# A change to a kernel

A Trainium2 kernel in raw Bass. Each change is traced through the code before it is run; then its result is given, and at the end why.

## The inputs

From the reference program:

~~~python
D_MODEL = 1024
BATCH = 1
SEQ = 128
DEPTH = 2
DEC_BATCH = 1
DEC_SEQ = 512
PAST_LEN = 128
GRID_W = 64
N_MIXERS = 2
N_DA = (DEPTH + 1) // 2
N_MLA = DEPTH // 2
DA_HEADS = 8
DA_HEAD_DIM = 64
DA_V_DIM = 2 * DA_HEAD_DIM
MLA_HEADS = 16
MLA_Q_LORA = 512
MLA_KV_LORA = 256
MLA_NOPE = 64
MLA_ROPE = 32
MLA_QK_DIM = MLA_NOPE + MLA_ROPE
MLA_V_DIM = 64
PEER_HEADS = 8
PEER_N_KEYS = 128
PEER_N_EXPERTS = PEER_N_KEYS * PEER_N_KEYS
PEER_KEY_DIM = 256
PEER_HALF = PEER_KEY_DIM // 2
PEER_TOPK = 16
Q_BLOCK = 128
TOK_BLOCK = 128
ROPE_BASE = 10000.0
EPS = 1e-6
kernel_name = "hybrid_diffattn_mla_peer_prefix_dit_step"
~~~

The reference program's inputs, by name, type and shape:

~~~text
x_prompt: float32 [1, 128, 1024]
x_sample: float32 [1, 512, 1024]
cache_da_k: float32 [1, 1, 128, 16, 64]
cache_da_v: float32 [1, 1, 128, 8, 128]
cache_mla_ckv: float32 [1, 1, 128, 256]
cache_mla_kpe: float32 [1, 1, 128, 32]
c: float32 [1, 1024]
c_ctx: float32 [1024]
norm1: float32 [2, 1024]
norm2: float32 [2, 1024]
ada_w: float32 [2, 1024, 6144]
ada_b: float32 [2, 6144]
da_wq: float32 [1, 1024, 1024]
da_wk: float32 [1, 1024, 1024]
da_wv: float32 [1, 1024, 1024]
da_wo: float32 [1, 1024, 1024]
da_q_norm: float32 [1, 64]
da_k_norm: float32 [1, 64]
da_lq1: float32 [1, 64]
da_lk1: float32 [1, 64]
da_lq2: float32 [1, 64]
da_lk2: float32 [1, 64]
da_subln: float32 [1, 128]
mla_wdq: float32 [1, 1024, 512]
mla_qa_norm: float32 [1, 512]
mla_wuq: float32 [1, 512, 1536]
mla_wdkv: float32 [1, 1024, 288]
mla_kv_norm: float32 [1, 256]
mla_wukv: float32 [1, 256, 2048]
mla_q_norm: float32 [1, 96]
mla_k_norm: float32 [1, 96]
mla_wo: float32 [1, 1024, 1024]
peer_wq: float32 [2, 1024, 2048]
peer_keys: float32 [2, 8, 2, 128, 128]
peer_u: float32 [2, 16384, 1024]
peer_v: float32 [2, 16384, 1024]
~~~

## The kernel

This version passes the check below. Parts that the changes do not touch are left out, as marked.

~~~python
from contextlib import ExitStack
import numpy as np
import concourse.bass as bass
from concourse import mybir
F32 = mybir.dt.float32
F32R = mybir.dt.float32r
U32 = mybir.dt.uint32
ALU = mybir.AluOpType
ACT = mybir.ActivationFunctionType
AX = mybir.AxisListType.X
P = 128
D = 1024
DC = D // P
TS, TP, TC = 512, 128, 128
T = TS + TP
TK = T + TC
SEG = ((0, 0, TS), (1, TS, T))
EPS = 1e-6
HDA, DDA, VDA = 8, 64, 128
HM, DN, DR, DV = 16, 64, 32, 64
DQ = DN + DR
GH = HM // 2
QL, KL = 512, 256
HP, NK, TOPK = 8, 128, 16
HC = 2 * HP
NE = 2
NG = 2 * NE
# ... lines 28 to 33 stand in the diff
J_WQ, J_WK, J_WV, J_WO0 = 24, 26, 28, 30
# ... lines 35 to 41 stand in the diff
        if name not in sems:
            sems[name] = es.enter_context(nc.semaphore(name))
        return sems[name]
    def sb(stack, name, shape, dt=F32):
        return stack.enter_context(nc.sbuf_tensor(name, shape, dt))
    xT = sb(es, "xT", [P, DC, T])
    hT = sb(es, "hT", [P, DC, T])
    mod = sb(es, "mod", [P, 2, 48, 2])
    ada_b = sb(es, "ada_b", [P, 2, 48])
    c_in = sb(es, "c_in", [P, DC, 2])
# ... lines 52 to 62 stand in the diff
    ring = sb(es, "ring", [P, SLOTS, 4096])
    ps = es.enter_context(nc.psum_tensor("ps", [P, 8, 512], F32))
    ones, ident, rot_da, rot_mla, place = (consts[:, k, :] for k in range(5))
    def bank2(b, n=T, p=P):
        return ps[0:p, b:b + 2, :].rearrange("p a n -> p (a n)")[:, 0:n]
# ... lines 68 to 71 left out
    def chunk_in(e, j):
        e.wait_ge(sem(f"chunk_in{j % SLOTS}"), 16 * (j // SLOTS + 1))
    def load_chunk(sp, ring, j, read):
# ... lines 75 to 81 stand in the diff
                for name, t in (("c_in", c_in), ("norms", norms), ("gains", gains), ("lam_in", lam_in),
                                ("consts", consts), ("ada_b", ada_b), ("ind", ind), ("iota", iota), ("xT", xT)):
                    sp.dma_start(t[:], inp[name]).then_inc(sem("inputs_in"), 16)
                sp.dma_start(indT[:], inp["indT"]).then_inc(sem("inputs_in"), 16)
                for j in range(SLOTS):
                    sp.dma_start(ring[:, j, :], inp["wts"][j]).then_inc(sem(f"chunk_in{j}"), 16)
                with sp.Fori(1, 24 // SLOTS) as i:
                    for s in range(SLOTS):
                        sp.wait_ge(sem("ada_mm"), i * SLOTS + (s - SLOTS + 1))
                        src = inp["wts"][bass.ds(i * SLOTS + s, 1)].rearrange("a p n -> p (a n)")
# ... lines 92 to 112 left out
            def _(act):
                act.wait_ge(sem("inputs_in"), 160)
                act.activation(c_silu[:], c_in[:], ACT.Silu).then_inc(sem("silu"), 1)
                act.wait_ge(sem("mod_v"), 4)
                act.activation(lam[:, 0:2], lam[:, 0:2], ACT.Exp).then_inc(sem("silu"), 1)
                with act.Fori(0, 24 // SLOTS) as i:
                    for s in range(SLOTS):
                        act.wait_ge(sem("ada_mm"), i * SLOTS + (s + 1))
                        act.copy(rows[:, bass.ds((i * SLOTS + s) * 512, 512)], ps[0:2, s, :])\
                           .then_inc(sem("ada_row"), 1)
# ... lines 123 to 148 left out
    def norm(l, half, sq):
        n = f"norm{l}{half}_"
        with nc.Block() as block:
            @block.scalar
            def _(act):
                for k in range(DC):
                    act.activation(sq[:, k, :], xT[:, k, :], ACT.Square).then_inc(sem(n + "sq"), 1)
                act.wait_ge(sem(n + "mm"), 1)
                act.activation(sq[:, 0, :], bank2(0), ACT.Sqrt, bias=eps[:], scale=1.0 / D).then_inc(sem(n + "sd"), 1)
                for k in range(DC):
                    for c, a, b in SEG:
                        act.wait_ge(sem(n + "v"), 1 + 2 * k + c + 1)
                        act.activation(hT[:, k, a:b], hT[:, k, a:b], ACT.Identity,
                                       bias=mod[:, l, 24 * half + k, c:c + 1])
            @block.tensor
            def _(pe):
                for k in range(DC):
                    pe.wait_ge(sem(n + "sq"), k + 1)
                    mm = product(pe, bank2(0), ones, sq[:, k, :], k == 0, k == DC - 1)
                mm.then_inc(sem(n + "mm"), 1)
            @block.vector
            def _(v):
                v.wait_ge(sem(n + "sd"), 1)
                v.reciprocal(sq[:, 1, :], sq[:, 0, :]).then_inc(sem(n + "v"), 1)
                v.wait_ge(sem(n + "v"), 1)
                for k in range(DC):
                    for c, a, b in SEG:
# ... lines 176 to 182 stand in the diff
            def _(sp):
                sp.dma_start(cos[:], inp["cos_da"]).then_inc(sem("da_in"), 16)
                sp.dma_start(sin[:], inp["sin_da"]).then_inc(sem("da_in"), 16)
                sp.dma_start(V[:, 5, :], inp["cache_v"]).then_inc(sem("da_in"), 16)
                sp.dma_start(kT[:, :, T:TK], inp["cache_k"]).then_inc(sem("da_in"), 16)
# ... lines 188 to 283 left out
    def diff_attention(qT, kT, V, oT, pr, pT):
# ... lines 285 to 288 left out
        with nc.Block() as block:
# ... lines 290 to 350 left out
            def _(act):
# ... lines 352 to 361 left out
                def copies(w):
# ... lines 363 to 367 left out
                    act.copy(pT[:, w % 2, 0:n], bank2(4, n)).then_inc(sem("da_pT"), 1)
                def results(w):
                    hd, qb = items[w]
                    act.wait_ge(sem("da_pv"), w + 1)
                    act.copy(oT[:, hd, qb * P:(qb + 1) * P], ps[:, 6 + w % 2, 0:P]).then_inc(sem("da_o"), 1)
                for w in range(len(items) + 2):
                    if w < len(items):
                        exps(w)
                    if 1 <= w <= len(items):
# ... lines 377 to 383 stand in the diff
                for h in range(HDA):
                    if h >= 2:
                        act.wait_ge(sem("sub_mm"), h - 1)
                    act.activation(scr[:, 1 + h % 2, :], oT[:, h, :], ACT.Square).then_inc(sem("sub_sq"), 1)
                act.wait_ge(sem("sub_mm"), HDA)
                act.activation(scr[0:16, 0, :], bank2(0, T, 16), ACT.Sqrt, bias=eps[0:16], scale=1.0 / VDA)\
                   .then_inc(sem("sub_sd"), 1)
# ... lines 391 to 403 left out
            def _(v):
                v.wait_ge(sem("sub_sd"), 1)
                v.reciprocal(scr[0:16, 3, :], scr[0:16, 0, :]).then_inc(sem("sub_v"), 1)
                for h in range(HDA):
                    v.wait_ge(sem("sub_bc"), h + 1)
                    v.scalar_tensor_tensor(oT[:, h, :], oT[:, h, :], gains[:, 2:3], bank2(2 + 2 * (h % 3)),
                                           ALU.mult, ALU.mult).then_inc(sem("sub_v"), 1)
# ... lines 411 to 414 left out
            def _(sp):
                read = {j0 + c: (sem(n + "mm"), 4 * (c + 1)) for c in range(2)}
                for j in nxt:
                    load_chunk(sp, ring, j, read)
# ... lines 419 to 430 left out
                    mm.then_inc(sem(n + "mm"), 1)
            @block.vector
            def _(v):
                for nb in range(DC):
                    v.wait_ge(sem(n + "mm"), nb + 1)
                    for c, a, b in SEG:
                        v.scalar_tensor_tensor(xT[:, nb, a:b], bank2(2 * (nb % 4))[:, a:b], mod[:, l, 16 + nb, c:c + 1],
                                               xT[:, nb, a:b], ALU.mult, ALU.add).then_inc(sem(n + "v"), 1)
    def mla_compress(ring, cqT, ckvT, kpeT, cos, sin, scr):
        parts = [("q", nb) for nb in range(4)] + [("kv", nb) for nb in range(3)]
        with nc.Block() as block:
            @block.sync
            def _(sp):
                sp.dma_start(cos[:], inp["cos_mla"]).then_inc(sem("mla_in"), 16)
                sp.dma_start(sin[:], inp["sin_mla"]).then_inc(sem("mla_in"), 16)
                sp.dma_start(ckvT[:, :, T:TK], inp["cache_ckv"]).then_inc(sem("mla_in"), 16)
                sp.dma_start(kpeT[:, T:TK], inp["cache_kpe"]).then_inc(sem("mla_in"), 16)
# ... lines 448 to 450 left out
                load_chunk(sp, ring, J_GROUP + 2, read)
                sp.wait_ge(sem("cmp_v"), 2 + 4 + 2)
                sp.dma_start(outs["ckv"], ckvT[:, :, TS:T]).then_inc(sem("stored"), 16)
# ... lines 454 to 460 stand in the diff
                    which, nb = parts[i]
                    pe.wait_ge(sem("cmp_a"), 2 * (i + 1))
                    product(pe, bank2(4 if which == "q" else 6), ones, scr[:, 1 + i % 2, :], nb == 0,
# ... lines 464 to 479 left out
            def _(act):
                for i, (which, nb) in enumerate(parts):
                    act.wait_ge(sem("cmp_mm"), i + 1)
                    src = bank2(2 * (i % 2))
# ... lines 484 to 494 left out
                act.activation(scr[:, 3, :], bank2(6), ACT.Sqrt, bias=eps[:], scale=1.0 / KL).then_inc(sem("cmp_sd"), 1)
            @block.vector
            def _(v):
                s = sem("cmp_v")
                v.wait_ge(sem("cmp_sd"), 2)
                v.reciprocal(scr[:, 0, :], scr[:, 0, :]).then_inc(s, 1)
                v.reciprocal(scr[:, 3, :], scr[:, 3, :]).then_inc(s, 1)
                v.wait_ge(s, 2)
                for nb in range(2):
# ... lines 504 to 510 stand in the diff
        wk = ring[:, jk % SLOTS, 0:2 * GH * DQ].rearrange("p (c n) -> p c n", c=2)
        wv = ring[:, jk % SLOTS, 2 * GH * DQ:2 * GH * (DQ + DV)].rearrange("p (c n) -> p c n", c=2)
        items = [(0, h) for h in range(GH)] + [(1, h) for h in range(GH)]
        cols = (T, TK)
        with nc.Block() as block:
            @block.sync
            def _(sp):
                if g == 0:
                    load_chunk(sp, ring, J_GROUP + 3, {J_GROUP: (sem(n + "mm"), GH)})
                else:
                    load_chunk(sp, ring, J_WO1, {})
                    load_chunk(sp, ring, J_WO1 + 1, {J_GROUP + 2: (sem(n + "mm"), GH)})
# ... lines 523 to 528 left out
                            h == 0, h == GH - 1).then_inc(sem(n + "sq"), 1)
# ... lines 530 to 542 left out
                    mm.then_inc(sem(n + "mm"), 1)
# ... lines 544 to 568 left out
                    act.wait_ge(sem(n + "mm"), i + 1)
# ... lines 570 to 572 left out
                        act.wait_ge(sem(n + "sq"), i - 1)
# ... lines 574 to 576 left out
                    act.wait_ge(sem(n + "sq"), 8 * (which + 1))
# ... lines 578 to 603 left out
    def mla_attention(g, qT, kT, V, oT, pr, pT):
        items = [(h, qb) for h in range(GH) for qb in range(TB)]
        scale = DQ ** -0.5
        n_ = "ma_"
# ... lines 608 to 610 left out
        with nc.Block() as block:
# ... lines 612 to 674 left out
            def _(act):
# ... lines 676 to 696 left out
                for w in range(len(items) + 2):
                    if w < len(items):
                        exps(w)
                    if 1 <= w <= len(items):
# ... lines 701 to 707 stand in the diff
        idxf = top[:, 1]
        fs = top[:, 2, 0:HP]
        posu = pos[:, 1, 0:HP]
        pi, pj = top[:, 3, 0:HP], top[:, 3, HP:HC]
        sel = top[:, 4:6, 0:HP]
        PER = 5 * HC + 2 + 5 * HP + 2 + 2 + 1 + 6 + 3 + 1
        with nc.Block() as block:
            @block.sync
            def _(sp):
                chunk_in(sp, J_PQ[l])
                sp.dma_start(w3[:], inp["wts"][J_PQ[l] + 3]).then_inc(sem(f"chunk_in{J_PQ[l] % SLOTS}"), 16)
                sp.dma_start(keysT[:], inp["keysT"][l]).then_inc(sem("keys_in"), 16)
# ... lines 720 to 739 left out
                        pe.wait_ge(sem(n_ + "sc"), tb)
# ... lines 741 to 762 left out
                        act.wait_ge(sem(n_ + "free"), tb)
                    act.copy(sc[:].rearrange("p h n -> p (h n)"), ps[:, 0:4, :].rearrange("p a n -> p (a n)"))\
                       .then_inc(sem(n_ + "sc"), 1)
# ... lines 766 to 770 left out
            def _(v):
                s = sem(n_ + "v")
                with v.Fori(0, TB) as tb:
# ... lines 774 to 777 left out
                    v.wait_ge(sem(n_ + "sc"), tb + 1)
# ... lines 779 to 848 left out
                    v.tensor_reduce(small[:, HP:2 * HP], fs, AX, ALU.add).then_inc(s, 1)
                    k += 1
                    done(k)
                    v.reciprocal(small[:, 2 * HP:3 * HP], small[:, HP:2 * HP]).then_inc(s, 1)
                    k += 1
                    done(k)
                    v.tensor_tensor(fs, fs, small[:, 2 * HP:3 * HP].unsqueeze(2).to_broadcast([P, HP, 16]), ALU.mult)\
                     .then_inc(s, 1)
                    k += 1
# ... lines 858 to 863 stand in the diff
                    v.wait_ge(sem(n_ + "free"), tb + 1)
# ... lines 865 to 871 stand in the diff
                body(i, False)
        with nc.Block() as block:
            @block.vector
            def _(v):
                def step(i, first):
                    for q in range(4):
                        if not (first and q < 2):
                            v.wait_ge(sem(n_ + "mm"), i * 4 + (q - 1))
                        v.tensor_copy(now[:, q % 2], selT[:, :, bass.ds(i * (4 * SUB) + q * SUB, SUB)])\
                         .then_inc(sem(n_ + "now"), 1)
                        v.wait_ge(sem(n_ + "now"), i * 4 + (q + 1))
                        v.tensor_tensor(one1[:, q % 2], now[:, q % 2, 0, :].unsqueeze(2).to_broadcast([P, SUB, P]),
                                        iota[:].unsqueeze(1).to_broadcast([P, SUB, P]), ALU.is_equal)\
                         .then_inc(sem(n_ + "one1"), 1)
# ... lines 886 to 888 left out
                             .then_inc(sem(n_ + "one2"), 1)
                each(v, step)
            @block.tensor
            def _(pe):
                def step(i, first):
                    for q in range(4):
                        b = 4 * (q % 2)
                        pe.wait_ge(sem(n_ + "one1"), i * 4 + (q + 1))
                        pe.wait_ge(sem(n_ + "one2"), i * (4 * SUB) + (q + 1) * SUB)
# ... lines 898 to 902 left out
                        mm.then_inc(sem(n_ + "mm"), 1)
                each(pe, step)
            @block.scalar
            def _(act):
                def step(i, first):
                    for q in range(4):
                        b = 4 * (q % 2)
                        act.wait_ge(sem(n_ + "mm"), i * 4 + (q + 1))
                        if q % 2 == 0 and not first:
                            act.wait_ge(sem(n_ + f"out{q // 2}"), i * 16)
                        src = ps[:, b:b + 4, :].rearrange("p b (t n) -> p (b t) n", t=4)\
                            .rearrange("p t (g k) -> p t g k", k=NG)
                        dst = stage[:, q // 2, :, (q % 2) * SUB:(q % 2 + 1) * SUB, :].rearrange("p g t k -> p t g k")
                        act.copy(dst, src).then_inc(sem(n_ + "g"), 1)
# ... lines 917 to 922 stand in the diff
                        dst = g_dram[:, :, bass.ds(i * (2 * BT) + q * BT, BT), :].rearrange("g p t k -> p g (t k)")
# ... lines 924 to 1145 stand in the diff
                norm(1, 0, sb(s2, "sq_mla", [P, DC, T]))
            cqT = sb(st, "cqT", [P, 4, T])
            ckvT = sb(st, "ckvT", [P, 2, TK])
            kpeT = sb(st, "kpeT", [DR, TK])
            cos, sin = sb(st, "cos_mla", [P, TK]), sb(st, "sin_mla", [P, TK])
            with ExitStack() as s2:
                mla_compress(ring, cqT, ckvT, kpeT, cos, sin, sb(s2, "scr_c", [P, 4, T]))
            qT, kT = sb(st, "qTm", [P, GH, T]), sb(st, "kTm", [P, GH, TK])
# ... lines 1154 to 1160 stand in the diff
            out_product(1, ring, hT, J_WO1, range(J_PQ[1], J_PQ[1] + 3))
        expert_layer(1)
        with nc.Block() as block:
            @block.sync
            def _(sp):
                sp.dma_start(outs["y"], xT[:]).then_inc(sem("stored"), 16)
                sp.wait_ge(sem("stored"), 80)
LAM_INIT = 0.8 - 0.6 * float(np.exp(-0.3 * 0))
OUTS = {"y": (P, DC, T), "da_k": (P, HDA, TP), "da_v": (TP, HDA * VDA), "ckv": (P, 2, TP), "kpe": (DR, TP)}
def rope_tables():
# ... lines 1171 to 1174 left out
    for rows, width, first, d in ((64, T, 0, 64), (DQ, TK, DN, DR)):
        cos, sin = np.ones((rows, width), f), np.zeros((rows, width), f)
        h = d // 2
        inv = (f(1.0) / (f(10000.0) ** (np.arange(0, h, 2, dtype=f) / f(h)))).astype(f)
        for j in range(d):
            pos = row if j < h else col
# ... lines 1181 to 1183 left out
    (c0, s0), (c1, s1) = out
    pad = lambda a: np.concatenate([a, np.zeros((P - DQ, TK), f)])
    return np.tile(c0, (2, 1)), np.tile(s0, (2, 1)), pad(c1), pad(s1)
def turn(first, d, n=P):
# ... lines 1188 to 1196 left out
def chunked(w, cols=512):
    K, N = w.shape
    a = np.asarray(w).reshape(K // P, P, N // cols, cols).transpose(2, 1, 0, 3).reshape(N // cols, P, (K // P) * cols)
    return np.pad(a, ((0, 0), (0, 0), (0, 4096 - a.shape[2])))
def kernel(**inputs):
# ... lines 1202 to 1229 left out
    indT = np.zeros((16, 2, 8, P), f)
# ... lines 1231 to 1243 left out
    sent = {
# ... lines 1245 to 1256 left out
        "cache_k": a["cache_da_k"][0, 0].reshape(TC, HDA, P).transpose(2, 1, 0),
        "cache_v": a["cache_da_v"][0, 0].reshape(TC, HDA * VDA),
        "cache_ckv": a["cache_mla_ckv"][0, 0].T.reshape(2, P, TC).transpose(1, 0, 2),
# ... lines 1260 to 1266 stand in the diff
    nc = bacc.Bacc("TRN2", target_bir_lowering=False, num_devices=1)
# ... lines 1268 to 1275 stand in the diff
            r["out_da_k"].transpose(2, 1, 0).reshape(1, 1, TP, 2 * HDA, DDA),
            r["out_da_v"].reshape(1, 1, TP, HDA, VDA),
            r["out_ckv"].transpose(2, 1, 0).reshape(1, 1, TP, KL),
            r["out_kpe"].T.reshape(1, 1, TP, DR))
~~~

## The check

Each version is built for the chip and then run in the instruction-level simulator with its race detector on. The run must end, and the outputs must be finite and agree with the reference within bounds. A version can fail by a data race, a semaphore race, a deadlock, NaN or inf, wrong values, a read of memory that it has not written, or a refusal by the build. The simulator fills memory that was never written with NaN and refuses most reads of bytes that still belong to an earlier tile.

## Change 1, to the kernel above

~~~diff
--- before.py
+++ after.py
@@ -28,6 +28,9 @@
 GROUPS = NK // NG
 TB = T // P
 BT = 32
+TD = 3 * P
+GB = (3, 4)
+GSLOTS = 6
 NEG = -3.0e38
 SLOTS = 3
 J_ADA = (0, 12)
@@ -35,7 +38,7 @@
 J_PQ = (32, 44)
 J_WDQ, J_WDKV, J_GROUP, J_WO1 = 36, 37, 38, 42
 N_CHUNKS = 48
-def mixed(nc, cst, inp, outs, g_dram):
+def mixed(nc, cst, inp, outs, g_dram, x_dram):
     es = ExitStack()
     sems = {}
     def sem(name):
@@ -52,11 +55,9 @@
     c_silu = sb(es, "c_silu", [P, DC, 2])
     norms = sb(es, "norms", [P, 4, DC])
     gains = sb(es, "gains", [P, 16])
-    lam_in = sb(es, "lam_in", [P, 4, DDA])
     lam = sb(es, "lam", [P, 8])
     consts = sb(es, "consts", [P, 5, P])
     ind = sb(es, "ind", [P, 3, 8, 16])
-    indT = sb(es, "indT", [16, 2, 8, P])
     iota = sb(es, "iota", [P, P])
     eps = sb(es, "eps", [P, 1])
     small = sb(es, "small", [P, 64])
@@ -75,7 +76,7 @@
         if j - SLOTS in read:
             sp.wait_ge(*read[j - SLOTS])
         sp.dma_start(ring[:, j % SLOTS, :], inp["wts"][j]).then_inc(sem(f"chunk_in{j % SLOTS}"), 16)
-    def modulation(ring, rows):
+    def modulation(ring, rows, lam_in, indT):
         with nc.Block() as block:
             @block.sync
             def _(sp):
@@ -176,7 +177,7 @@
                         v.scalar_tensor_tensor(hT[:, k, a:b], xT[:, k, a:b],
                                                mod[:, l, 24 * half + 8 + k, c:c + 1], sq[:, 1, a:b],
                                                ALU.mult, ALU.mult).then_inc(sem(n + "v"), 1)
-    def diff_qkv(ring, qT, kT, V, cos, sin, scr):
+    def diff_qkv(ring, indT, qT, kT, V, cos, sin, scr):
         rs = scr[:, 0, :]
         with nc.Block() as block:
             @block.sync
@@ -377,7 +378,7 @@
                         copies(w - 1)
                     if w >= 2:
                         results(w - 2)
-    def diff_subnorm(oT, scr):
+    def diff_subnorm(indT, oT, scr):
         with nc.Block() as block:
             @block.scalar
             def _(act):
@@ -454,7 +455,7 @@
                 sp.wait_ge(sem("cmp_a"), 2 * 6 + 1)
                 sp.dma_start(outs["kpe"], kpeT[:, TS:T]).then_inc(sem("stored"), 16)
                 sp.wait_ge(sem("stored"), 64)
-                sp.wait_ge(sem("mla_in"), 64)
+                sp.wait_ge(sem("mla_in"), 80)
             @block.tensor
             def _(pe):
                 def squares(i):
@@ -504,7 +505,7 @@
                     v.tensor_tensor(ckvT[:, nb, 0:T], ckvT[:, nb, 0:T], scr[:, 3, :], ALU.mult).then_inc(s, 1)
                 for nb in range(4):
                     v.tensor_tensor(cqT[:, nb, :], cqT[:, nb, :], scr[:, 0, :], ALU.mult).then_inc(s, 1)
-    def mla_heads(g, ring, cqT, ckvT, kpeT, qT, kT, V, cos, sin, scr, xk):
+    def mla_heads(g, ring, indT, cqT, ckvT, kpeT, qT, kT, V, cos, sin, scr, xk):
         n = f"mh{g}_"
         jq, jk = J_GROUP + 2 * g, J_GROUP + 2 * g + 1
         wq = ring[:, jq % SLOTS, :].rearrange("p (c n) -> p c n", c=4)
@@ -701,7 +702,7 @@
                         copies(w - 1)
                     if w >= 2:
                         results(w - 2)
-    def expert_choice(l, w3, pqT, keysT, selT, sc, s2, cand, c2, top, eq, pos):
+    def expert_choice(l, w3, pqT, keysT, selT, rows, gates, sc, s2, cand, c2, top, eq, pos):
         n_ = f"ch{l}_"
         vals = top[:, 0]
         idxu = pos[:, 0]
@@ -858,6 +859,9 @@
                     assert k == PER - 1, (k, PER)
                     done(k)
                     v.tensor_copy(small[:, 60:61], small[:, 0:1]).then_inc(s, 1)
+                    v.scalar_tensor_tensor(rows[:, bass.ds(tb * P, P)], sel[:, 0].rearrange("p h k -> p (h k)"), float(NK),
+                                           sel[:, 1].rearrange("p h k -> p (h k)"), ALU.mult, ALU.add)
+                    v.tensor_copy(gates[:, bass.ds(tb * P, P)], fs.rearrange("p h k -> p (h k)"))
                     v.wait_ge(sem(n_ + "t"), tb + 1)
                     v.tensor_copy(selT[:, :, bass.ds(tb * P, P)], ps[:, 4, 0:3 * P].rearrange("p (k t) -> p k t", k=3))\
                      .then_inc(sem(n_ + "free"), 1)
@@ -865,7 +869,7 @@
     def gate_matrix(l, selT, now, one1, one2, stage):
         n_ = f"gm{l}_"
         SUB = 16
-        STEPS = T // (4 * SUB)
+        STEPS = TD // (4 * SUB)
         def each(e, body):
             body(0, True)
             with e.Fori(1, STEPS) as i:
@@ -917,6 +921,7 @@
                 each(act, step)
             @block.sync
             def _(sp):
+                sp.dma_start(x_dram, xT[:]).then_inc(sem("x_away"), 16)
                 with sp.Fori(0, STEPS) as i:
                     for q in range(2):
                         sp.wait_ge(sem(n_ + "g"), i * 4 + 2 * (q + 1))
@@ -924,222 +929,263 @@
                         sp.dma_start(dst, stage[:, q].rearrange("p g t k -> p g (t k)")).then_inc(sem(n_ + f"out{q}"), 16)
                 for q in range(2):
                     sp.wait_ge(sem(n_ + f"out{q}"), 16 * STEPS)
-    def experts(l, G, Wf, Us, Vs, Ws, hs):
-        n_ = f"ex{l}_"
-        HT = T // 2
+                sp.wait_ge(sem("x_away"), 16 * (l + 1))
+    def experts(l, rows, gates, hs, ht, Us, Vs, Gt, rawu, rawv, Ws, gbuf, act4):
+        n_ = "ex_"
         N = P // NE
-        Y = hT
-        Ur = ring[:, 0, 0:NE * D].rearrange("p (k c n) -> p k c n", k=NE, c=DC)
-        Vr = ring[:, 0, NE * D:2 * NE * D].rearrange("p (k d) -> p k d", k=NE)
-        def halves(b):
-            return ps[:, b:b + 2, 0:HT]
-        def loads(sp, i, first=False):
-            for s in range(2):
-                if not (first and s == 0):
-                    sp.wait_ge(sem(n_ + "ul"), i * (2 * NE) + s * NE)
-                src = inp["u"][l, bass.ds(i * 2 + s, 1)].rearrange("a p k -> p (a k)")
-                sp.dma_start(Ur.rearrange("p k c n -> p (k c n)"), src).then_inc(sem(n_ + "u_in"), 16)
-                if s == 0:
-                    if not first:
-                        sp.wait_ge(sem(n_ + "wg"), i * (4 * NE))
-                    src = g_dram[bass.ds(i, 1)].rearrange("a p t k -> p (a t k)")
-                    sp.dma_start(G[:].rearrange("p t k -> p (t k)"), src).then_inc(sem(n_ + "g_in"), 16)
-                if not (first and s == 0):
-                    sp.wait_ge(sem(n_ + "vl"), i * (2 * NE) + s * NE)
-                src = inp["v"][l, :, bass.ds(i * 2 + s, 1)].rearrange("p a k -> p (a k)")
-                sp.dma_start(Vr.rearrange("p k d -> p (k d)"), src).then_inc(sem(n_ + "v_in"), 16)
+        NI = 2 * P
+        flat = hT[:].rearrange("p k n -> p (k n)")
+        Yg = [flat[:, k * D:(k + 1) * D] for k in range(2)]
+        Yb = [flat[:, k * D:(k + 1) * D] for k in range(2, 4)]
+        free = xT[:].rearrange("p k n -> p (k n)")
+        slots = [free[:, 0:2 * D], free[:, 2 * D:4 * D]] + [gbuf[:, k, :] for k in range(GSLOTS - 2)]
+        Wf = ring[:, 2, 2 * TD * NG:2 * TD * NG + NE * TD].rearrange("p (k t) -> p k t", k=NE)
+        Yd = [x[:, :, :].rearrange("p k n -> p (k n)")[:, 0:D] for x in (rawu, rawv)] + [ring[:, 2, 0:D]]
+        def up_bank(k):
+            return ps[:, 6 + k, 0:TD]
         with nc.Block() as block:
             @block.sync
             def _(sp):
-                loads(sp, 0, True)
-                with sp.Fori(1, N // 2) as i:
-                    loads(sp, i)
+                for i in range(N):
+                    s = i % 2
+                    if i >= 2:
+                        sp.wait_ge(sem(n_ + "ul"), NE * (i - 1))
+                    sp.dma_start(rawu[:, s, :], inp["u"][l, i]).then_inc(sem(n_ + f"u_in{s}"), 16)
+                    if i % 2 == 0:
+                        g = i // 2
+                        if g >= 2:
+                            sp.wait_ge(sem(n_ + "wg"), 2 * NE * (g - 1))
+                        sp.dma_start(Gt[:, g % 2, :, :].rearrange("p t k -> p (t k)"),
+                                     g_dram[g].rearrange("p t k -> p (t k)")).then_inc(sem(n_ + f"g_in{g % 2}"), 16)
+                    if i >= 2:
+                        sp.wait_ge(sem(n_ + "vl"), NE * (i - 1))
+                    sp.dma_start(rawv[:, s, :], inp["v"][l, i]).then_inc(sem(n_ + f"v_in{s}"), 16)
+                sp.wait_ge(sem(n_ + "acc"), NI)
+                sp.dma_start(xT[:], x_dram).then_inc(sem("x_back"), 16)
+            @block.gpsimd
+            def _(pool):
+                for m in range(NI):
+                    b, j = divmod(m, P)
+                    if m >= GSLOTS:
+                        pool.wait_ge(sem(n_ + "acc"), m - GSLOTS + 1)
+                    c = GB[b] * P + j
+                    pool.indirect_dma_start(out=slots[m % GSLOTS], out_offset=None, in_=inp[f"uv{l}"],
+                                            in_offset=bass.IndirectOffsetOnAxis(ap=rows[:, c:c + 1], axis=0))\
+                        .then_inc(sem(n_ + f"row_in{m % GSLOTS}"), 16)
             @block.tensor
             def _(pe):
-                def split_product(out, at_l, at_r, first, last):
-                    for n, (x, y) in enumerate(((0, 0), (0, 1), (1, 0))):
-                        for hf in range(2):
-                            mm = pe.matmul(out[:, hf], at_l(x), at_r(y, hf), start=first and n == 0, stop=last and n == 2)
-                    return mm
-                def up(i, s, first=False):
+                def up(i):
                     for k in range(NE):
-                        pe.wait_ge(sem(n_ + "ul"), i * (2 * NE) + (s * NE + k + 1))
-                        if not first:
-                            pe.wait_ge(sem(n_ + "gelu"), i * (2 * NE) + (s * NE + k - 1))
+                        pe.wait_ge(sem(n_ + "ul"), NE * i + k + 1)
+                        if i >= 1:
+                            pe.wait_ge(sem(n_ + "gelu"), NE * (i - 1) + k + 1)
                         for dc in range(DC):
-                            mm = split_product(halves(2 * k), lambda x: Us[x][:, k, dc, :],
-                                               lambda y, hf: hs[y][:, dc, hf * HT:(hf + 1) * HT], dc == 0, dc == DC - 1)
+                            for x, y in ((0, 0), (0, 1), (1, 0)):
+                                mm = pe.matmul(up_bank(k), Us[x][:, k, dc * P:(dc + 1) * P], hs[y][:, dc, :],
+                                               start=dc == 0 and x + y == 0, stop=dc == DC - 1 and x == 1)
                         mm.then_inc(sem(n_ + "a"), 1)
-                def down(i, s, first=False):
-                    pe.wait_ge(sem(n_ + "wl"), i * (2 * NE) + (s + 1) * NE)
-                    pe.wait_ge(sem(n_ + "vl"), i * (2 * NE) + (s + 1) * NE)
-                    for db in range(DC):
-                        if not (first and db < 2):
-                            pe.wait_ge(sem(n_ + "yv"), i * (2 * DC) + (s * DC + db - 1))
-                        for k in range(NE):
-                            mm = split_product(halves(4 + 2 * (db % 2)), lambda x: Vs[x][:, k, db * P:(db + 1) * P],
-                                               lambda y, hf: Ws[s % 2][y][:, k, hf * HT:(hf + 1) * HT], k == 0, k == NE - 1)
+                def down(i):
+                    for k in range(NE):
+                        pe.wait_ge(sem(n_ + "wl"), NE * i + k + 1)
+                        pe.wait_ge(sem(n_ + "vl"), NE * i + k + 1)
+                        for x, y in ((0, 0), (1, 0), (0, 1)):
+                            for tb in range(3):
+                                for half in range(2):
+                                    mm = pe.matmul(ps[:, 2 * tb + half, :], Ws[i % 2][x][:, k, tb * P:(tb + 1) * P],
+                                                   Vs[y][:, k, half * 512:(half + 1) * 512],
+                                                   start=i == 0 and k == 0 and x + y == 0,
+                                                   stop=i == N - 1 and k == NE - 1 and y == 1)
                         mm.then_inc(sem(n_ + "y"), 1)
+                for b in range(2):
+                    for dc in range(DC):
+                        mm = pe.transpose(ps[:, 2 * b + dc // 4, (dc % 4) * P:(dc % 4 + 1) * P],
+                                          hT[:, dc, GB[b] * P:(GB[b] + 1) * P], ident)
+                    mm.then_inc(sem(n_ + "ht"), 1)
                 pe.wait_ge(sem(n_ + "hl"), 1)
-                up(0, 0, True)
-                up(0, 1)
-                down(0, 0, True)
-                with pe.Fori(1, N // 2) as i:
-                    up(i, 0)
-                    down(i, -1)
-                    up(i, 1)
-                    down(i, 0)
-                down(N // 2, -1)
+                pe.wait_ge(sem(n_ + "htc"), 2)
+                up(0)
+                for i in range(N):
+                    if i + 1 < N:
+                        up(i + 1)
+                    down(i)
+                for tb in range(3):
+                    pe.wait_ge(sem(n_ + "yc"), tb + 1)
+                for b in range(2):
+                    pe.wait_ge(sem(n_ + "ysum"), b + 1)
+                for dc in range(DC):
+                    if dc >= 4:
+                        pe.wait_ge(sem(n_ + "x"), 2 * (dc - 3))
+                    out = bank2(2 * (dc % 4))
+                    for tb in range(TB):
+                        src = (Yd[tb] if tb < 3 else Yb[tb - 3])[:, dc * P:(dc + 1) * P]
+                        mm = pe.transpose(out[:, tb * P:(tb + 1) * P], src, ident)
+                    mm.then_inc(sem(n_ + "yt"), 1)
             @block.scalar
             def _(act):
-                def round_u(i, s, first=False):
+                def round_u(i, k):
+                    if k == 0:
+                        act.wait_ge(sem(n_ + f"u_in{i % 2}"), 16 * (i // 2 + 1))
+                    if i >= 1:
+                        act.wait_ge(sem(n_ + "a"), NE * (i - 1) + k + 1)
+                    act.copy(Us[0][:, k, :], rawu[:, i % 2, k * D:(k + 1) * D]).then_inc(sem(n_ + "uh"), 1)
+                def round_v(i, k):
+                    if k == 0:
+                        act.wait_ge(sem(n_ + f"v_in{i % 2}"), 16 * (i // 2 + 1))
+                    if i >= 1:
+                        act.wait_ge(sem(n_ + "y"), NE * (i - 1) + k + 1)
+                    act.copy(Vs[0][:, k, :], rawv[:, i % 2, k * D:(k + 1) * D]).then_inc(sem(n_ + "vh"), 1)
+                def gelu(i, k):
+                    act.wait_ge(sem(n_ + "a"), NE * i + k + 1)
+                    if i >= 1:
+                        act.wait_ge(sem(n_ + "wl"), NE * (i - 1) + k + 1)
+                    act.activation(Wf[:, k, :], up_bank(k), ACT.Gelu_apprx_tanh).then_inc(sem(n_ + "gelu"), 1)
+                def round_w(i, k):
+                    act.wait_ge(sem(n_ + "wg"), NE * i + k + 1)
+                    if i >= 2:
+                        act.wait_ge(sem(n_ + "y"), NE * (i - 2) + k + 1)
+                    act.copy(Ws[i % 2][0][:, k, :], Wf[:, k, :]).then_inc(sem(n_ + "wh"), 1)
+                def row_gelu(n):
+                    act.wait_ge(sem(n_ + "dot"), 2 * (n + 1))
+                    act.activation(act4[:, n % 2, 0:2], act4[:, n % 2, 0:2], ACT.Gelu_apprx_tanh)\
+                       .then_inc(sem(n_ + "rg"), 1)
+                act.copy(hs[0][:], hT[:, :, 0:TD]).then_inc(sem(n_ + "hh"), 1)
+                for b in range(2):
+                    act.wait_ge(sem(n_ + "ht"), b + 1)
+                    act.copy(ht[:, b, :], ps[:, 2 * b:2 * b + 2, :].rearrange("p a n -> p (a n)")).then_inc(sem(n_ + "htc"), 1)
+                for k in range(NE):
+                    round_u(0, k)
+                for i in range(N):
                     for k in range(NE):
-                        if k == 0:
-                            act.wait_ge(sem(n_ + "u_in"), i * 32 + 16 * (s + 1))
-                        if not first:
-                            act.wait_ge(sem(n_ + "a"), i * (2 * NE) + ((s - 1) * NE + k + 1))
-                        act.copy(Us[0][:, k], Ur[:, k]).then_inc(sem(n_ + "uh"), 1)
-                def round_v(i, s, first=False):
-                    act.wait_ge(sem(n_ + "v_in"), i * 32 + 16 * (s + 1))
-                    if not first:
-                        act.wait_ge(sem(n_ + "y"), i * (2 * DC) + s * DC)
-                    act.copy(Vs[0][:], Vr).then_inc(sem(n_ + "vh"), 1)
-                def gelus(i, s, first=False):
+                        row_gelu(2 * i + k)
+                        gelu(i, k)
+                        if i + 1 < N:
+                            round_u(i + 1, k)
+                        round_w(i, k)
                     for k in range(NE):
-                        act.wait_ge(sem(n_ + "a"), i * (2 * NE) + (s * NE + k + 1))
-                        if not first:
-                            act.wait_ge(sem(n_ + "wl"), i * (2 * NE) + ((s - 1) * NE + k + 1))
-                        act.activation(Wf[:, k, :].rearrange("p (a n) -> p a n", a=2), halves(2 * k),
-                                       ACT.Gelu_apprx_tanh).then_inc(sem(n_ + "gelu"), 1)
-                act.copy(hs[0][:], hT[:]).then_inc(sem(n_ + "hh"), 1)
-                round_u(0, 0, True)
-                round_v(0, 0, True)
-                gelus(0, 0, True)
-                round_u(0, 1)
-                gelus(0, 1)
-                with act.Fori(1, N // 2) as i:
-                    round_u(i, 0)
-                    round_v(i, -1)
-                    gelus(i, 0)
-                    round_u(i, 1)
-                    round_v(i, 0)
-                    gelus(i, 1)
-                round_v(N // 2, -1)
+                        round_v(i, k)
+                act.wait_ge(sem(n_ + "y"), NE * N)
+                for tb in range(3):
+                    act.copy(Yd[tb], ps[:, 2 * tb:2 * tb + 2, :].rearrange("p a n -> p (a n)")).then_inc(sem(n_ + "yc"), 1)
             @block.vector
             def _(v):
-                def rest_u(i, s, k):
-                    v.wait_ge(sem(n_ + "uh"), i * (2 * NE) + (s * NE + k + 1))
-                    v.tensor_tensor(Us[1][:, k], Ur[:, k], Us[0][:, k].bitcast(F32), ALU.subtract)\
-                     .then_inc(sem(n_ + "ul"), 1)
-                def rest_v(i, s):
-                    v.wait_ge(sem(n_ + "vh"), i * 2 + (s + 1))
+                def rest_u(i, k):
+                    v.wait_ge(sem(n_ + "uh"), NE * i + k + 1)
+                    v.tensor_tensor(Us[1][:, k, :], rawu[:, i % 2, k * D:(k + 1) * D], Us[0][:, k, :].bitcast(F32),
+                                    ALU.subtract).then_inc(sem(n_ + "ul"), 1)
+                def rest_v(i, k):
+                    v.wait_ge(sem(n_ + "vh"), NE * i + k + 1)
+                    v.tensor_tensor(Vs[1][:, k, :], rawv[:, i % 2, k * D:(k + 1) * D], Vs[0][:, k, :].bitcast(F32),
+                                    ALU.subtract).then_inc(sem(n_ + "vl"), 1)
+                def gate(i, k):
+                    g = i // 2
+                    if i % 2 == 0 and k == 0:
+                        v.wait_ge(sem(n_ + f"g_in{g % 2}"), 16 * (g // 2 + 1))
+                    v.wait_ge(sem(n_ + "gelu"), NE * i + k + 1)
+                    v.tensor_tensor(Wf[:, k, :], Wf[:, k, :], Gt[:, g % 2, :, NE * (i % 2) + k], ALU.mult)\
+                     .then_inc(sem(n_ + "wg"), 1)
+                def rest_w(i, k):
+                    v.wait_ge(sem(n_ + "wh"), NE * i + k + 1)
+                    v.tensor_tensor(Ws[i % 2][1][:, k, :], Wf[:, k, :], Ws[i % 2][0][:, k, :].bitcast(F32), ALU.subtract)\
+                     .then_inc(sem(n_ + "wl"), 1)
+                def dots(n):
+                    for m in (2 * n, 2 * n + 1):
+                        v.wait_ge(sem(n_ + f"row_in{m % GSLOTS}"), 16 * (m // GSLOTS + 1))
+                        if m >= 4:
+                            v.wait_ge(sem(n_ + "rw"), n - 1)
+                        u = slots[m % GSLOTS][:, 0:D]
+                        v.scalar_tensor_tensor(u, u, 1.0, ht[:, m // P, :], ALU.mult, ALU.mult,
+                                               accum_out=act4[:, n % 2, m % 2:m % 2 + 1]).then_inc(sem(n_ + "dot"), 1)
+                def accs(n):
+                    v.wait_ge(sem(n_ + "rg"), n + 1)
+                    c = GB[2 * n // P] * P + 2 * n % P
+                    v.tensor_tensor(act4[:, n % 2, 2:4], act4[:, n % 2, 0:2], gates[:, c:c + 2], ALU.mult)\
+                     .then_inc(sem(n_ + "rw"), 1)
+                    v.wait_ge(sem(n_ + "rw"), n + 1)
+                    for m in (2 * n, 2 * n + 1):
+                        y, x, w = Yg[m % 2], slots[m % GSLOTS][:, D:2 * D], act4[:, n % 2, 2 + m % 2:3 + m % 2]
+                        if m % P < 2:
+                            v.tensor_scalar(y, x, w, None, ALU.mult).then_inc(sem(n_ + "acc"), 1)
+                        else:
+                            v.wait_ge(sem(n_ + "acc"), m - 1)
+                            v.scalar_tensor_tensor(y, x, w, y, ALU.mult, ALU.add).then_inc(sem(n_ + "acc"), 1)
+                    if (2 * n + 2) % P == 0:
+                        v.wait_ge(sem(n_ + "acc"), 2 * n + 2)
+                        b = 2 * n // P
+                        v.tensor_tensor(Yb[b], Yg[0], Yg[1], ALU.add).then_inc(sem(n_ + "ysum"), 1)
+                        v.wait_ge(sem(n_ + "ysum"), b + 1)
+                v.wait_ge(sem(n_ + "hh"), 1)
+                v.tensor_tensor(hs[1][:], hT[:, :, 0:TD], hs[0][:].bitcast(F32), ALU.subtract).then_inc(sem(n_ + "hl"), 1)
+                v.wait_ge(sem(n_ + "hl"), 1)
+                v.wait_ge(sem(n_ + "htc"), 2)
+                for k in range(NE):
+                    rest_u(0, k)
+                for i in range(N):
                     for k in range(NE):
-                        v.tensor_tensor(Vs[1][:, k], Vr[:, k], Vs[0][:, k].bitcast(F32), ALU.subtract)\
-                         .then_inc(sem(n_ + "vl"), 1)
-                def weigh(i, s, first=False):
-                    if s % 2 == 0:
-                        v.wait_ge(sem(n_ + "g_in"), i * 16 + 16)
+                        dots(2 * i + k)
+                        gate(i, k)
+                        if i + 1 < N:
+                            rest_u(i + 1, k)
+                        accs(2 * i + k)
+                        rest_w(i, k)
                     for k in range(NE):
-                        n = i * (2 * NE) + (s * NE + k + 1)
-                        w, (wh, wl) = Wf[:, k, :], [x[:, k, :] for x in Ws[s]]
-                        v.wait_ge(sem(n_ + "gelu"), n)
-                        v.tensor_tensor(w, w, G[:, :, s * NE + k], ALU.mult).then_inc(sem(n_ + "wg"), 1)
-                        v.wait_ge(sem(n_ + "wg"), n + n - 1)
-                        if not first:
-                            v.wait_ge(sem(n_ + "y"), i * (2 * DC) + (s - 1) * DC)
-                        v.tensor_copy(wh, w).then_inc(sem(n_ + "wg"), 1)
-                        v.wait_ge(sem(n_ + "wg"), n + n)
-                        v.tensor_tensor(wl, w, wh.bitcast(F32), ALU.subtract).then_inc(sem(n_ + "wl"), 1)
-                def add(i, s, dbs, first=False):
-                    for db in dbs:
-                        v.wait_ge(sem(n_ + "y"), i * (2 * DC) + (s * DC + db + 1))
-                        if not first:
-                            v.wait_ge(sem(n_ + "yv"), i * (2 * DC) + ((s - 1) * DC + db + 1))
-                        y = Y[:, db, :].rearrange("p (a n) -> p a n", a=2)
-                        v.tensor_tensor(y, halves(4 + 2 * (db % 2)), y, ALU.add).then_inc(sem(n_ + "yv"), 1)
-                def step(i, s, first=False, last=False):
-                    weigh(i, s)
-                    add(i, s - 1, range(0, 4), first)
-                    if not last:
-                        rest_u(i, s + 1, 0)
-                    add(i, s - 1, range(4, 6), first)
-                    if not last:
-                        for k in range(1, NE):
-                            rest_u(i, s + 1, k)
-                    add(i, s - 1, range(6, 8), first)
-                    rest_v(i, s)
-                v.wait_ge(sem(n_ + "hh"), 1)
-                v.tensor_tensor(hs[1][:], hT[:], hs[0][:].bitcast(F32), ALU.subtract).then_inc(sem(n_ + "hl"), 1)
-                v.wait_ge(sem(n_ + "hl"), 1)
-                v.memset(Y[:], 0.0).then_inc(sem(n_ + "hl"), 1)
-                for k in range(NE):
-                    rest_u(0, 0, k)
-                rest_v(0, 0)
-                weigh(0, 0, True)
-                for k in range(NE):
-                    rest_u(0, 1, k)
-                v.wait_ge(sem(n_ + "hl"), 2)
-                weigh(0, 1, True)
-                add(0, 0, range(0, 4), True)
-                rest_u(1, 0, 0)
-                add(0, 0, range(4, 6), True)
-                for k in range(1, NE):
-                    rest_u(1, 0, k)
-                add(0, 0, range(6, 8), True)
-                rest_v(1, -1)
-                with v.Fori(1, N // 2 - 1) as i:
-                    step(i, 0)
-                    step(i, 1)
-                step(N // 2 - 1, 0)
-                step(N // 2 - 1, 1, last=True)
-                add(N // 2, -1, range(8))
-                v.wait_ge(sem(n_ + "yv"), N * DC)
+                        rest_v(i, k)
+                v.wait_ge(sem("x_back"), 16 * (l + 1))
                 for dc in range(DC):
+                    v.wait_ge(sem(n_ + "yt"), dc + 1)
                     for c, a, b in SEG:
-                        v.scalar_tensor_tensor(xT[:, dc, a:b], Y[:, dc, a:b], mod[:, l, 40 + dc, c:c + 1], xT[:, dc, a:b],
-                                               ALU.mult, ALU.add).then_inc(sem(n_ + "x"), 1)
+                        v.scalar_tensor_tensor(xT[:, dc, a:b], bank2(2 * (dc % 4))[:, a:b], mod[:, l, 40 + dc, c:c + 1],
+                                               xT[:, dc, a:b], ALU.mult, ALU.add).then_inc(sem(n_ + "x"), 1)
     def expert_layer(l):
         with ExitStack() as st:
-            selT = sb(st, f"selT{l}", [P, 3, T])
-            with ExitStack() as s2:
-                with ExitStack() as s3:
-                    norm(l, 1, sb(s3, f"sq{l}", [P, DC, T]))
-                pqT = sb(s2, f"pqT{l}", [P, 2, HC, P])
-                with ExitStack() as s3:
-                    expert_choice(l, sb(s3, f"w3{l}", [P, 4096]), pqT, sb(s3, f"keysT{l}", [P, HC, NK]), selT, sb(s3, f"sc{l}", [P, HC, NK]),
-                                  sb(s3, f"s2{l}", [P, HC, NK]), sb(s3, f"cand{l}", [P, HP, 16, 16]),
-                                  sb(s3, f"c2{l}", [P, HP, 16, 16]), sb(s3, f"top{l}", [P, 6, HC, 16]),
-                                  sb(s3, f"eq{l}", [P, HP, 16, 16]), sb(s3, f"pos{l}", [P, 2, HC, 16], U32))
-            with ExitStack() as s2:
-                gate_matrix(l, selT, sb(s2, f"now{l}", [P, 2, 3, 16]), sb(s2, f"one1{l}", [P, 2, 16, P]),
-                            sb(s2, f"one2{l}", [P, 2, 16, P]), sb(s2, f"stage{l}", [P, 2, GROUPS, BT, NG]))
-        with ExitStack() as st:
+            rows, gates = sb(st, f"rows{l}", [P, T], U32), sb(st, f"gates{l}", [P, T])
+            with ExitStack() as s1:
+                selT = sb(s1, f"selT{l}", [P, 3, T])
+                with ExitStack() as s2:
+                    with ExitStack() as s3:
+                        norm(l, 1, sb(s3, f"sq{l}", [P, DC, T]))
+                    pqT = sb(s2, f"pqT{l}", [P, 2, HC, P])
+                    with ExitStack() as s3:
+                        expert_choice(l, sb(s3, f"w3{l}", [P, 4096]), pqT, sb(s3, f"keysT{l}", [P, HC, NK]), selT, rows, gates,
+                                      sb(s3, f"sc{l}", [P, HC, NK]),
+                                      sb(s3, f"s2{l}", [P, HC, NK]), sb(s3, f"cand{l}", [P, HP, 16, 16]),
+                                      sb(s3, f"c2{l}", [P, HP, 16, 16]), sb(s3, f"top{l}", [P, 6, HC, 16]),
+                                      sb(s3, f"eq{l}", [P, HP, 16, 16]), sb(s3, f"pos{l}", [P, 2, HC, 16], U32))
+                with ExitStack() as s2:
+                    gate_matrix(l, selT, sb(s2, f"now{l}", [P, 2, 3, 16]), sb(s2, f"one1{l}", [P, 2, 16, P]),
+                                sb(s2, f"one2{l}", [P, 2, 16, P]), sb(s2, f"stage{l}", [P, 2, GROUPS, BT, NG]))
             def pair(name, shape):
                 return [sb(st, f"{name}{l}{part}", shape, F32R) for part in "hl"]
-            experts(l, ring[:, 1, 0:T * NG].rearrange("p (t k) -> p t k", k=NG),
-                    ring[:, 2, 0:NE * T].rearrange("p (k t) -> p k t", k=NE),
-                    pair("U", [P, NE, DC, P]), pair("Vx", [P, NE, D]), [pair("W0", [P, NE, T]), pair("W1", [P, NE, T])],
-                    pair("h", [P, DC, T]))
+            experts(l, rows, gates, pair("h", [P, DC, TD]), sb(st, f"ht{l}", [P, 2, D]), pair("U", [P, NE, D]),
+                    pair("V", [P, NE, D]), ring[:, 2, 0:2 * TD * NG].rearrange("p (s t k) -> p s t k", s=2, t=TD),
+                    ring[:, 0, :].rearrange("p (s n) -> p s n", s=2), ring[:, 1, :].rearrange("p (s n) -> p s n", s=2),
+                    [pair("W0", [P, NE, TD]), pair("W1", [P, NE, TD])], sb(st, f"gbuf{l}", [P, GSLOTS - 2, 2 * D]),
+                    sb(st, f"act4{l}", [P, 2, 4]))
     with es:
         with ExitStack() as st:
+            indT = sb(st, "indT_da", [16, 2, 8, P])
             with ExitStack() as s2:
-                modulation(ring, sb(s2, "rows", [2, 24 * 512]))
+                modulation(ring, sb(s2, "rows", [2, 24 * 512]), sb(s2, "lam_in", [P, 4, DDA]), indT)
             kT = sb(st, "kT", [P, HDA, TK])
             norm(0, 0, kT[:, :, 0:T])
             qT = sb(st, "qT", [P, HDA, T])
             V = sb(st, "V", [P, 6, HDA * VDA])
             with ExitStack() as s2:
                 cos, sin = sb(s2, "cos_da", [P, T]), sb(s2, "sin_da", [P, T])
-                diff_qkv(ring, qT, kT, V, cos, sin, sb(s2, "scr_da", [P, 6, T]))
+                diff_qkv(ring, indT, qT, kT, V, cos, sin, sb(s2, "scr_da", [P, 6, T]))
             with ExitStack() as s2:
                 diff_attention(qT, kT, V, hT, sb(s2, "pr_da", [P, 2, 2, T]), sb(s2, "pT_da", [P, 2, T]))
-            diff_subnorm(hT, kT[:, 0:4, 0:T])
+            diff_subnorm(indT, hT, kT[:, 0:4, 0:T])
             out_product(0, ring, hT, J_WO0, range(J_PQ[0], J_PQ[0] + 3))
         expert_layer(0)
         with ExitStack() as st:
+            indT = sb(st, "indT_mla", [16, 2, 8, P])
             with nc.Block() as block:
                 @block.sync
                 def _(sp):
+                    for name in sorted(sems):
+                        if name.startswith("ex_"):
+                            sp.sem_clear(sems[name])
+                    sp.dma_start(indT[:], inp["indT"]).then_inc(sem("mla_in"), 16)
                     for j in range(J_WDQ, J_WDQ + 2):
                         load_chunk(sp, ring, j, {})
             with ExitStack() as s2:
@@ -1154,7 +1200,7 @@
             V = sb(st, "Vm", [P, 6, GH * DV])
             for g in range(2):
                 with ExitStack() as s2:
-                    mla_heads(g, ring, cqT, ckvT, kpeT, qT, kT, V, cos, sin, sb(s2, f"scr_m{g}", [16, 4, TK]),
+                    mla_heads(g, ring, indT, cqT, ckvT, kpeT, qT, kT, V, cos, sin, sb(s2, f"scr_m{g}", [16, 4, TK]),
                               sb(s2, f"xk{g}", [P, 2, TK]))
                 with ExitStack() as s2:
                     mla_attention(g, qT, kT, V, hT, sb(s2, f"pr_m{g}", [P, 2, 1, T]), sb(s2, f"pT_m{g}", [P, 2, T]))
@@ -1260,7 +1306,9 @@
         "cache_kpe": a["cache_mla_kpe"][0, 0].T,
         "keysT": a["peer_keys"].reshape(2, HC, NK, P).transpose(0, 3, 1, 2),
         "u": a["peer_u"].reshape(2, NK, NK // NE, NE, DC, P).transpose(0, 2, 5, 3, 4, 1).reshape(2, NK // NE, P, NE * DC * P),
-        "v": a["peer_v"].reshape(2, NK, NK // NE, NE * D),
+        "v": a["peer_v"].reshape(2, NK, NK // NE, NE * D).transpose(0, 2, 1, 3),
+        "uv0": np.concatenate([a["peer_u"][0], a["peer_v"][0]], 1),
+        "uv1": np.concatenate([a["peer_u"][1], a["peer_v"][1]], 1),
         "wts": np.concatenate(wts, 0),
     }
     assert sent["wts"].shape[0] == N_CHUNKS
@@ -1268,8 +1316,9 @@
     arrays = {"in_" + k: np.ascontiguousarray(v) for k, v in sent.items()}
     inp = {k: nc.dram_tensor("in_" + k, arrays["in_" + k].shape, F32, kind="ExternalInput").ap() for k in sent}
     outs = {k: nc.dram_tensor("out_" + k, s, F32, kind="ExternalOutput").ap() for k, s in OUTS.items()}
-    g_dram = nc.dram_tensor("gates", (GROUPS, P, T, NG), F32, kind="Internal").ap()
-    mixed(nc, None, inp, outs, g_dram)
+    g_dram = nc.dram_tensor("gates", (GROUPS, P, TD, NG), F32, kind="Internal").ap()
+    x_dram = nc.dram_tensor("x_away", (P, DC, T), F32, kind="Internal").ap()
+    mixed(nc, None, inp, outs, g_dram, x_dram)
     r = run_bass_kernel_spmd(nc, [arrays], core_ids=[0]).results[0]
     y = r["out_y"].transpose(1, 0, 2).reshape(D, T).T
     return (y[TS:].reshape(1, TP, D), y[:TS].reshape(1, TS, D),
~~~

### Trace

1. Hunks in order.
 - Constants TD=384, GB=(3,4), GSLOTS=6; x_dram parameter.
 - lam_in and indT leave the outer stack and become arguments.
 - mla_compress waits mla_in 80.
 - expert_choice writes rows (U32) and gates; gate_matrix runs 6 steps and stores xT to x_dram.
 - experts is rewritten: three dense token blocks and two gathered ones; semaphores "ex_*"; banks 0-5 down, 6-7 up; xT and hT reused.
 - expert_layer allocates anew; "ex_" semaphores are cleared between layers.
 - Host: v transposed, uv0/uv1 added, g_dram cut to TD.

2. Does it fit? Resident bytes: xT and hT 40960, ring 49152, mod 768, ada_b 384, c_in, c_silu and gains 192, norms 128, lam 32, consts 2560, ind 1536, iota 512, eps 4 (32 padded), small 256. Sum 96512 with padding. Experts: rows+gates 5120, h pair 24576, ht 8192, U 16384, V 16384, W0/W1 12288, gbuf 32768, act4 32. Sum 115744. Total 212256 against 208 KiB = 212992, so 736 bytes remain. The Trainium skill's SBUF page gives about 208 KiB usable after the scratch. Whatever small constants the builder itself places must fit in 736 bytes; that is not printed. Other phases are smaller.

3. Moved inputs. modulation still issues nine loads plus indT: 160, as awaited. indT_da lives through diff_subnorm. indT_mla is loaded with 16 on mla_in before mla_compress adds 64; the wait for 80 at that block's end is the full total, and mla_heads comes afterwards. Any mla_in wait in left-out lines is not visible.

4. rows and gates. The reads of sel and fs follow `done(k)` with k=PER-1, which covers the earlier vector writes. sel[:, 0] is [P,8,16] and flattens to 128 columns; key0*128+key1 is at most 16383, exact in fp32 and in U32. Neither new instruction increments, so PER holds. Could the next tb overwrite sel or fs first? The selT copy and all later vector increments stand behind the reads on the strict FIFO vector queue. The gather agrees with the dense layout: u index = a*128 + b*2 + k. Which of one1/one2 is stationary is left out.

5. gate_matrix. STEPS=384/64=6; dst reaches 5*64+32+32=384, g_dram's extent. The xT store is awaited at 16*(l+1) before the block ends, so the gathers in the next block cannot overwrite unsaved bytes.

6. Start of experts. PE transposes hT blocks 3 and 4 into banks 0-1 and 2-3; act reads each pair after "ht" b+1, and meanwhile PE works in other banks. `pe.wait_ge(sem(n_ + "htc"), 2)` precedes all later matmuls. Vector waits hh, hl and htc before any Yg write, so hT has been fully read. ht column dc*128+d matches u's D order.

7. Dense loop, first trips. ul reaches 2 from rest_u(0,·); up(0) gives a=1,2. Act: row_gelu(0) needs dot 2, which vector issues before gate(0,0). gelu(0,0) then lets gate raise wg to 1. round_u(1,0) needs a≥1 and u_in1 16; rest_u(1,0) needs uh 3; accs(0) needs rg 1; round_w needs wg 1; rest_w needs wh 1. No cycle. PE up(1) needs ul 3,4 and gelu 1,2; down(0) needs wl and vl 1,2, and round_v(0) supplies vh.

8. Middle, i=10. sp's u load 10 waits ul 18 (trip 8 consumed, same slot); its G load g=5 waits wg 16 (g=3, trips 6-7); its v load waits vl 18. Act round_u(11,0) waits a 21, gelu(10,0) wl 19, round_w y 17, round_v(10,0) y 19: down(9), reached once up(10) is done. All increments stand earlier. Last, i=63: no up(64); down(63) lifts y to 128. No deadlock is left here. Each DMA slot has its own semaphore, and the next load is issued only after the previous count was consumed, as the DMA page demands.

9. PSUM accumulation. up restarts each group in bank 6+k with start at dc=0, x+y=0; 384 fp32 fit a bank. down's start is true for one matmul per bank, at i=0, k=0, and no other start touches banks 0-5 until the end. The PSUM page's rule on two open groups in one bank is met: one group per bank. Orientation: Ws [a, token] against Vs [a, 512] gives [token, D], correct.

10. Gathers. uv has rows of 2048 floats and each slot 2048; xT gives slots 0-1 (4096 of 5120), gbuf four. m=6 waits acc 1: slot 0 finished. m=255 waits acc 250: m=249, the same slot 3. Dots for n need gathers up to 2n+1, hence acc 2n-4, given by accs(n-3). Progress holds.

11. Could act4 be overwritten early? dots(n) waits rw n-1, made by accs(n-2) after it read columns 0:2. Columns 2:4 are rewritten at n after accs(n-1), whose wait acc≥2n-2 (at n=65 the wait acc 128 at the end of accs(63)) covers the last use at n-2. Each statistic used as a scalar is preceded by `v.wait_ge(sem(n_ + "rw"), n + 1)`, which answers the Vector page's warning about stale [P,1] operands. That accum_out sums is assumed; the Trainium skill does not say which operation it uses in this instruction.

12. Yg sums. m=2 waits acc 1, the write of m=0; m=3 waits acc 2. At m=127 the sum waits acc 128, writes Yb[0] and waits ysum 1 before m=128 restarts Yg[0]. Yb occupies hT 2048:4096, disjoint from Yg.

13. Tail. After y=128 act copies to rawu, rawv and ring slot 2; PE had waited all ul, vl and wl, so those bytes have no reader left. Wf starts at 3072 and Yd[2] ends at 1024. PE waits yc 3 and ysum 2, then transposes into bank pairs; gelu's last reads of 6-7 precede via wl. dc=4 waits x 2, when dc=0 has been drained. tb=4 starts at column 512, the next bank, so no transpose straddles. xT returns after acc 256 and vector waits x_back.

14. Clears. sp.sem_clear comes in a later block than every wait and increment, and all DMA increments were awaited by act or vector; layer 1 starts from zero. x_away and x_back accumulate, and their waits use l+1. This rests on the block boundary as the barrier.

15. Weighing: no fault was met. Residual risks are the 736-byte margin, the sum meaning of accum_out and left-out mla_in waits. The riskiest new access is gathering into xT while x is away; `sp.wait_ge(sem("x_away"), 16 * (l + 1))` closes its start and `sp.wait_ge(sem(n_ + "acc"), NI)` its end. The expectation is a pass.

Verdict before the run: it passes the check (chance of passing: 82 in 100).

### Result

The version deadlocked.

~~~text
DeadlockException: Deadlock detected!
simulate(): machine quiescent with 6 timeline(s) still parked — deadlock:
  The program has branches, so an instruction said to be still to come may never run.
  Core 0: PL is stuck at I-23155 (DMACopy, kernel.py:972): it waits for descriptor-ring space: Sem175 is 288 and must be >= 960.
  Core 0: ACT is stuck at I-30410 (Activation, kernel.py:1049): ex_dot (Sem189) is 113 and must be >= 114. DVE I-32543 (TensorScalarPtr, kernel.py:1096) would add 1, but comes 1 instruction after I-32542, where DVE is stuck; 142 more instructions would add to it.
  Core 0: SP is stuck at I-22537 (DMACopy, kernel.py:962): ex_vl (Sem166) is 56 and must be >= 58. DVE I-32578 (TensorTensor, kernel.py:1077) would add 1, but comes 21 instructions after I-32542, where DVE is stuck; 71 more instructions would add to it.
  Core 0: DVE is stuck at I-32542 (EventSemaphore, just before kernel.py:1096): ex_row_in5 (Sem175) is 288 and must be >= 304. PL I-23155 (DMACopy, kernel.py:972) would add 16, but PL is stuck at it; 23 more instructions would add to it.
  Core 0: PE is stuck at I-26371 (EventSemaphore, just before kernel.py:984): ex_ul (Sem164) is 58 and must be >= 59. DVE I-32548 (TensorTensor, kernel.py:1073) would add 1, but comes 4 instructions after I-32542, where DVE is stuck; 69 more instructions would add to it.
~~~

## Trying a fix

The stuck gather is in layer 1. `ex_row_in5` counts m = 5, 11, ..., 251: 42 gathers, 672 per layer. Its 288 is 18 gathers, through m=107; the vector's 304 is m=113, the gather where PL stands. PL's 960 for descriptor-ring space equals 672 + 288: the space wait carries the total across layers, while `sp.sem_clear(sems[name])` has removed layer 0's 672. Gather 107 has landed, yet its ring space never counts as free. The vector stops, and ACT, PE and SP follow. Step 14 checked only the written waits. A repair can leave all six `row_in` semaphores running and add layer 0's count to the vector's wait. Slots 0-3 have 43 gathers, slots 4-5 have 42. Per-layer names would also serve, but take six more semaphores.

~~~diff
--- before.py
+++ after.py
@@ -1090,5 +1090,6 @@
                 def dots(n):
                     for m in (2 * n, 2 * n + 1):
-                        v.wait_ge(sem(n_ + f"row_in{m % GSLOTS}"), 16 * (m // GSLOTS + 1))
+                        v.wait_ge(sem(n_ + f"row_in{m % GSLOTS}"),
+                                  16 * (l * len(range(m % GSLOTS, NI, GSLOTS)) + m // GSLOTS + 1))
                         if m >= 4:
                             v.wait_ge(sem(n_ + "rw"), n - 1)
@@ -1184,5 +1185,5 @@
                 def _(sp):
                     for name in sorted(sems):
-                        if name.startswith("ex_"):
+                        if name.startswith("ex_") and not name.startswith("ex_row_in"):
                             sp.sem_clear(sems[name])
                     sp.dma_start(indT[:], inp["indT"]).then_inc(sem("mla_in"), 16)
~~~

Gather 113 of layer 1 now finds `ex_row_in5` at 672 + 288 = 960, and the vector waits for 976, which that gather supplies. Layer 0's waits are unchanged. No semaphore and no SBUF byte is added; the largest count is 2 * 43 * 16 = 1376. The other cleared semaphores belong to SP loads and engine instructions, which had passed into layer 1. What remains open is the numerical comparison at the end, not reached before. Chance of passing: 85 in 100.

The patched version passed the check.

The patched version passed, so the six gather counters can run through both layers and the two edits together end the deadlock; it was not run on a chip. Neither edit was tested alone. The patch cures the fault: the waits still name the same gathers, no overlap is lost, and only the clear of six semaphores is given up. The printed lines show no other place to mend.

## Why change 1 failed

The deciding rule is that a Pool gather may wait for ring space on an earlier gather's completion semaphore, at a total that runs on through a `sem_clear`. The wait comes from the message; the running total is read from its arithmetic and borne out by the pass. Why it first bites at m=113 is not shown.

Before the change, `n_ = f"ex{l}_"` gave each layer its own names, and the printed lines neither cleared a semaphore nor gathered through Pool.

Whether a chip would hang is unclear and was not run: how ring space is reclaimed there, and whether that wait is an instruction in the program, is not settled here.

The trace in hindsight. Step 14 went wrong in concluding that "layer 1 starts from zero": the semaphores did, but the ring's target did not. That all DMA increments were awaited by act or vector is true, but the step tested the clear against the waits written in the kernel only, and assumed nobody else kept a count on those semaphores. Step 10 closed the gathers with "Progress holds" from acc alone, without asking how Pool gets descriptor space, and step 8's "No deadlock is left here" rested on the same list of waits. Step 15 left ring space out of its risks, and its expectation of a pass was wrong.

The printed code had the materials: 256 `pool.indirect_dma_start` calls per layer, each signalling one of the `row_in` semaphores, and a clear by prefix between the layers. The Trainium skill's DMA page says that SWDGE descriptors go through rings in an SBUF carveout, and its page on debugging hangs names descriptor overflow on the Pool queue. That gave reason to ask what frees the ring; the exact accounting shows only in the message.

The recounts of written waits in steps 8 and 10 hold; the patched version keeps them and adds only layer 0's count to the gather wait.

To carry over. When a change clears semaphores between phases and one of them completes Pool-issued DMAs, check the descriptor-ring waits as well as the written ones: here the ring's target kept the total from before the clear.
